# Routing and token-gather stage of the MoE block: buffer placement, PSUM bank rotation, and the order of the one-hot, weight-row and slot-row work

A Trainium2 kernel in raw Bass, reviewed for correctness before it was run.

## The reference

~~~python
import math
import jax, jax.numpy as jnp
from jax import lax
import numpy as np
D_MODEL = 2048
BATCH = 1
SEQ = 256
DEPTH = 1
D_MIX = D_MODEL
D_ATTN = D_MIX // 2
D_SSM = D_MIX - D_ATTN
HEAD_DIM = 64
N_Q_HEADS = D_ATTN // HEAD_DIM
N_KV_HEADS = 2
Q_PER_KV = N_Q_HEADS // N_KV_HEADS
D_KV = N_KV_HEADS * HEAD_DIM
WINDOW = 128
BLOCK = 128
NUM_BUCKETS = 32
MAX_DISTANCE = 128
SSM_GROUP = 16
N_SSM_GROUPS = D_SSM // SSM_GROUP
SSM_STATE = 64
DT_MIN = 0.001
DT_MAX = 0.1
N_EXPERT_GROUPS = 4
EXPERTS_PER_GROUP = 8
TOP_K = 2
D_FF_EXPERT = 512
D_IN_PROJ = D_ATTN + 2 * D_KV + D_SSM
EPS = 1e-6
NEG_INF = -1e30
kernel_name = "hymba_swa_s5_hiermoe_block"
def rmsnorm(x, g):
    x32 = x.astype(jnp.float32)
    y = x32 * lax.rsqrt(jnp.mean(x32 * x32, axis=-1, keepdims=True) + EPS)
    return (y * g.astype(jnp.float32)).astype(x.dtype)
def t5_bucket(n):
    max_exact = NUM_BUCKETS // 2
    nf = jnp.maximum(n, 1).astype(jnp.float32)
    large = max_exact + (jnp.log(nf / max_exact) / math.log(MAX_DISTANCE / max_exact)
                         * (NUM_BUCKETS - max_exact)).astype(jnp.int32)
    large = jnp.minimum(large, NUM_BUCKETS - 1)
    return jnp.where(n < max_exact, n, large)
def band_offsets():
    i = jnp.arange(BLOCK)[:, None]
    j = jnp.arange(2 * BLOCK)[None, :]
    return i + BLOCK - j, j
def t5_block_bias(table):
    dist, _ = band_offsets()
    bias = table[t5_bucket(jnp.maximum(dist, 0))]
    return jnp.transpose(bias, (2, 0, 1)).astype(jnp.float32)
def sliding_window_attention(q, k, v, sinks, bias_table):
    bsz, seq = q.shape[0], q.shape[1]
    nb = seq // BLOCK
    qb = q.reshape(bsz, nb, BLOCK, N_KV_HEADS, Q_PER_KV, HEAD_DIM)
    def band(t):
        prev = jnp.pad(t, ((0, 0), (BLOCK, 0), (0, 0), (0, 0)))[:, :seq]
        prev = prev.reshape(bsz, nb, BLOCK, N_KV_HEADS, HEAD_DIM)
        cur = t.reshape(bsz, nb, BLOCK, N_KV_HEADS, HEAD_DIM)
        return jnp.concatenate([prev, cur], axis=2)
    kb, vb = band(k), band(v)
    scores = jnp.einsum('bnqkgd,bnskd->bnkgqs', qb, kb,
                        preferred_element_type=jnp.float32) * (HEAD_DIM ** -0.5)
    bias = t5_block_bias(bias_table).reshape(N_KV_HEADS, Q_PER_KV, BLOCK, 2 * BLOCK)
    scores = scores + bias
    dist, j = band_offsets()
    kpos = jnp.arange(nb)[:, None, None] * BLOCK - BLOCK + j[None]
    valid = (dist >= 0)[None] & (dist < WINDOW)[None] & (kpos >= 0)
    scores = jnp.where(valid[None, :, None, None], scores, NEG_INF)
    sink = jnp.broadcast_to(sinks.astype(jnp.float32).reshape(N_KV_HEADS, Q_PER_KV, 1, 1),
                            scores.shape[:-1] + (1,))
    probs = jax.nn.softmax(jnp.concatenate([scores, sink], axis=-1), axis=-1)[..., :-1]
    out = jnp.einsum('bnkgqs,bnskd->bnqkgd', probs.astype(vb.dtype), vb)
    return out.reshape(bsz, seq, N_Q_HEADS * HEAD_DIM)
def complex_affine_combine(c1, c2):
    a1r, a1i, b1r, b1i = c1
    a2r, a2i, b2r, b2i = c2
    return (a2r * a1r - a2i * a1i,
            a2r * a1i + a2i * a1r,
            a2r * b1r - a2i * b1i + b2r,
            a2r * b1i + a2i * b1r + b2i)
def s5_mixer(u, lam_re, lam_im, log_dt, b_re, b_im, c_re, c_im, d_skip, w_glu, b_glu):
    f32 = jnp.float32
    bsz, seq = u.shape[0], u.shape[1]
    ug = u.astype(f32).reshape(bsz, seq, N_SSM_GROUPS, SSM_GROUP)
    dt = jnp.exp(log_dt.astype(f32))[:, None]
    lr, li = lam_re.astype(f32), lam_im.astype(f32)
    mag = jnp.exp(lr * dt)
    ar, ai = mag * jnp.cos(li * dt), mag * jnp.sin(li * dt)
    den = lr * lr + li * li
    cr = ((ar - 1.0) * lr + ai * li) / den
    ci = (ai * lr - (ar - 1.0) * li) / den
    bu_r = jnp.einsum('blgh,gph->blgp', ug, b_re.astype(f32))
    bu_i = jnp.einsum('blgh,gph->blgp', ug, b_im.astype(f32))
    br = cr * bu_r - ci * bu_i
    bi = cr * bu_i + ci * bu_r
    a_r = jnp.broadcast_to(ar, br.shape)
    a_i = jnp.broadcast_to(ai, br.shape)
    _, _, xr, xi = lax.associative_scan(complex_affine_combine, (a_r, a_i, br, bi), axis=1)
    y = (jnp.einsum('ghp,blgp->blgh', c_re.astype(f32), xr)
         - jnp.einsum('ghp,blgp->blgh', c_im.astype(f32), xi)
         + d_skip.astype(f32) * ug)
    y = jax.nn.gelu(y.reshape(bsz, seq, D_SSM))
    y = y * jax.nn.sigmoid(y @ w_glu.astype(f32) + b_glu.astype(f32))
    return y.astype(u.dtype)
def hierarchical_moe(h, w_router_group, b_router_group, w_router_expert, b_router_expert,
                     w_gate, w_up, w_down):
    f32 = jnp.float32
    bsz, seq, d = h.shape
    t = h.reshape(bsz * seq, d)
    g_probs = jax.nn.softmax((t @ w_router_group).astype(f32) + b_router_group.astype(f32), axis=-1)
    g_idx = jnp.argmax(g_probs, axis=-1)
    g_gate = jnp.take_along_axis(g_probs, g_idx[:, None], axis=-1)
    e_logits = (jnp.einsum('td,gde->tge', t, w_router_expert).astype(f32)
                + b_router_expert.astype(f32))
    e_sel = jnp.take_along_axis(e_logits, g_idx[:, None, None], axis=1)[:, 0]
    top_vals, top_idx = lax.top_k(e_sel, TOP_K)
    top_w = jax.nn.softmax(top_vals, axis=-1) * g_gate
    expert_w = jnp.sum(jax.nn.one_hot(top_idx, EXPERTS_PER_GROUP, dtype=f32)
                       * top_w[..., None], axis=1)
    group_mask = jax.nn.one_hot(g_idx, N_EXPERT_GROUPS, dtype=f32)
    out = jnp.zeros((bsz * seq, d), f32)
    for g in range(N_EXPERT_GROUPS):
        gate = jnp.einsum('td,edf->tef', t, w_gate[g])
        up = jnp.einsum('td,edf->tef', t, w_up[g])
        wgt = (expert_w * group_mask[:, g:g + 1])[..., None]
        hid = (jax.nn.silu(gate) * up).astype(f32) * wgt
        out = out + jnp.einsum('tef,efd->td', hid.astype(t.dtype), w_down[g],
                               preferred_element_type=f32)
    return out.reshape(bsz, seq, d).astype(h.dtype)
def hybrid_layer(x, rel_bias_table, g_norm_mix, w_in, attn_sinks, lam_re, lam_im, log_dt,
                 ssm_b_re, ssm_b_im, ssm_c_re, ssm_c_im, ssm_d, w_glu, b_glu,
                 g_attn_out, g_ssm_out, w_out, g_norm_ffn, w_router_group, b_router_group,
                 w_router_expert, b_router_expert, w_gate, w_up, w_down):
    bsz, seq, _ = x.shape
    h = rmsnorm(x, g_norm_mix)
    proj = h @ w_in
    q, k, v, u = jnp.split(proj, [D_ATTN, D_ATTN + D_KV, D_ATTN + 2 * D_KV], axis=-1)
    q = q.reshape(bsz, seq, N_Q_HEADS, HEAD_DIM)
    k = k.reshape(bsz, seq, N_KV_HEADS, HEAD_DIM)
    v = v.reshape(bsz, seq, N_KV_HEADS, HEAD_DIM)
    attn = sliding_window_attention(q, k, v, attn_sinks, rel_bias_table)
    ssm = s5_mixer(u, lam_re, lam_im, log_dt, ssm_b_re, ssm_b_im, ssm_c_re, ssm_c_im,
                   ssm_d, w_glu, b_glu)
    mixed = jnp.concatenate([rmsnorm(attn, g_attn_out), rmsnorm(ssm, g_ssm_out)], axis=-1)
    x = x + mixed @ w_out
    x = x + hierarchical_moe(rmsnorm(x, g_norm_ffn), w_router_group, b_router_group,
                             w_router_expert, b_router_expert, w_gate, w_up, w_down)
    return x
def setup_inputs(seed: int = 0) -> dict:
    key = jax.random.key(seed)
    ks = jax.random.split(key, 32)
    f32 = jnp.float32
    nrm = lambda k, shape, scale: jax.random.normal(k, shape, f32) * scale
    L = DEPTH
    G, P, HG = N_SSM_GROUPS, SSM_STATE, SSM_GROUP
    NG, E, F = N_EXPERT_GROUPS, EXPERTS_PER_GROUP, D_FF_EXPERT
    lam_im = (jnp.pi * jnp.arange(P, dtype=f32))[None, None, :] + nrm(ks[6], (L, G, P), 0.01)
    log_dt = jax.random.uniform(ks[7], (L, G), f32, math.log(DT_MIN), math.log(DT_MAX))
    return {
        "x": nrm(ks[0], (BATCH, SEQ, D_MODEL), 1.0),
        "rel_bias_table": nrm(ks[1], (NUM_BUCKETS, N_Q_HEADS), 0.5),
        "g_norm_mix": 1.0 + nrm(ks[2], (L, D_MODEL), 0.02),
        "w_in": nrm(ks[3], (L, D_MODEL, D_IN_PROJ), D_MODEL ** -0.5),
        "attn_sinks": nrm(ks[4], (L, N_Q_HEADS), 0.5),
        "lam_re": -0.5 + nrm(ks[5], (L, G, P), 0.01),
        "lam_im": lam_im,
        "log_dt": log_dt,
        "ssm_b_re": nrm(ks[8], (L, G, P, HG), (2.0 * HG) ** -0.5),
        "ssm_b_im": nrm(ks[9], (L, G, P, HG), (2.0 * HG) ** -0.5),
        "ssm_c_re": nrm(ks[10], (L, G, HG, P), (2.0 * P) ** -0.5),
        "ssm_c_im": nrm(ks[11], (L, G, HG, P), (2.0 * P) ** -0.5),
        "ssm_d": nrm(ks[12], (L, G, HG), 1.0),
        "w_glu": nrm(ks[13], (L, D_SSM, D_SSM), D_SSM ** -0.5),
        "b_glu": nrm(ks[14], (L, D_SSM), 0.02),
        "g_attn_out": 1.0 + nrm(ks[15], (L, D_ATTN), 0.02),
        "g_ssm_out": 1.0 + nrm(ks[16], (L, D_SSM), 0.02),
        "w_out": nrm(ks[17], (L, D_MIX, D_MODEL), D_MIX ** -0.5),
        "g_norm_ffn": 1.0 + nrm(ks[18], (L, D_MODEL), 0.02),
        "w_router_group": nrm(ks[19], (L, D_MODEL, NG), D_MODEL ** -0.5),
        "b_router_group": nrm(ks[20], (L, NG), 0.01),
        "w_router_expert": nrm(ks[21], (L, NG, D_MODEL, E), D_MODEL ** -0.5),
        "b_router_expert": nrm(ks[22], (L, NG, E), 0.01),
        "w_gate": nrm(ks[23], (L, NG, E, D_MODEL, F), D_MODEL ** -0.5),
        "w_up": nrm(ks[24], (L, NG, E, D_MODEL, F), D_MODEL ** -0.5),
        "w_down": nrm(ks[25], (L, NG, E, F, D_MODEL), F ** -0.5),
        "g_final": 1.0 + nrm(ks[26], (D_MODEL,), 0.02),
    }
def reference(x, rel_bias_table, g_norm_mix, w_in, attn_sinks, lam_re, lam_im, log_dt,
              ssm_b_re, ssm_b_im, ssm_c_re, ssm_c_im, ssm_d, w_glu, b_glu,
              g_attn_out, g_ssm_out, w_out, g_norm_ffn, w_router_group, b_router_group,
              w_router_expert, b_router_expert, w_gate, w_up, w_down, g_final):
    for l in range(DEPTH):
        x = hybrid_layer(x, rel_bias_table, g_norm_mix[l], w_in[l], attn_sinks[l],
                         lam_re[l], lam_im[l], log_dt[l], ssm_b_re[l], ssm_b_im[l],
                         ssm_c_re[l], ssm_c_im[l], ssm_d[l], w_glu[l], b_glu[l],
                         g_attn_out[l], g_ssm_out[l], w_out[l], g_norm_ffn[l],
                         w_router_group[l], b_router_group[l], w_router_expert[l],
                         b_router_expert[l], w_gate[l], w_up[l], w_down[l])
    return rmsnorm(x, g_final)
_drawn_inputs = setup_inputs
def setup_inputs(seed=0):
    import zlib
    import numpy as np
    out = dict(_drawn_inputs(seed))
    spreads = {}
    factors = {'attn_sinks': 3.529,
     'lam_re': 8.0,
     'b_glu': 6.556,
     'g_attn_out': 4.316,
     'g_ssm_out': 4.005,
     'g_norm_ffn': 3.786,
     'b_router_group': 4.876,
     'b_router_expert': 7.642,
     'g_final': 2.902}
    for name, (base, spread) in spreads.items():
        noise = np.random.default_rng([zlib.crc32(name.encode()), seed]).standard_normal(out[name].shape)
        drawn = base * np.exp(spread * noise) if base else spread * noise
        out[name] = __import__('jax').numpy.asarray(drawn.astype(out[name].dtype))
    for name, factor in factors.items():
        out[name] = (out[name] * factor).astype(out[name].dtype)
    return out
~~~

## The kernel before

This version passed the check below.

Parts that the change does not touch are left out, as marked.

~~~python
from contextlib import ExitStack
import concourse.bass as bass
from concourse import mybir
F32 = mybir.dt.float32
F32R = mybir.dt.float32r
I32 = mybir.dt.int32
ALU = mybir.AluOpType
ACT = mybir.ActivationFunctionType
AX = mybir.AxisListType.X
P = 128
D, T, TB = 2048, 256, 2
DC = D // P
NH, HD = 16, 64
W = 128
G, SC, NS = 64, 16, 64
NPAIR = G // 2
Q = 4
NCH = T // Q
HP = NPAIR // 2
NE, NG, EG, FF = 32, 4, 8, 512
SLOTS = 2 * T
CAP = 64
XMAX = SLOTS // CAP
PADDED = SLOTS + CAP
RING, SLOT = 6, 4096
PRE = 2
N_WIN, N_GLU, N_OUT = 9, 2, 8
NPRE = N_WIN + N_GLU + N_OUT
EPS = 1e-6
NEG = -1e30
PI = 3.14159265358979
MAGIC = 12582912.0
TWO_PI_HI = 6.28125
TWO_PI_LO = 2 * PI - TWO_PI_HI
# ... lines 35 to 46 left out
def hymba_block(nc, a, out):
    with ExitStack() as ctx:
        def sem(name):
            return ctx.enter_context(nc.semaphore(name))
        with nc.sbuf_tensor("ring_mem", [P, RING * SLOT], F32) as ring_mem, \
                nc.sbuf_tensor("arena", [P, 2 * 9216 + 2 * 4096], F32) as arena:
            pass
        def over(name, floats, dt=F32):
            return ctx.enter_context(nc.sbuf_tensor(name, [P, floats], dt))
# ... lines 56 to 62 left out
        psum = ctx.enter_context(nc.psum_tensor("psum", [P, 8, 512], F32))
        skew = nc.dram_tensor("bias_skew", [NH, P, 384], F32, kind="Internal")
# ... lines 65 to 74 left out
        def small(name, shape, dt=F32):
            return ctx.enter_context(nc.sbuf_tensor(name, [P] + shape, dt))
        ssm_params = ctx.enter_context(nc.sbuf_tensor("ssm_params", [P, 42 * NPAIR], F32))
# ... lines 78 to 107 left out
        BP = (M0 + 2048, BP1)
# ... lines 109 to 117 left out
        cos_t = view(M0 + 16384, [HP, NCH])
        sin_t = view(M0 + 17408, [HP, NCH])
        full_tmp = view(M0 + 10240, [NPAIR, SC])
        h_sorted = view(M0, [DC, PADDED])
        h2 = view(M0 + 9216, [TB, D])
        h2T = view(M0 + 9216 + 4096, [DC, T])
        h2_lo, h2_hi = (parts[:, 4096 * k:4096 * k + 4096].rearrange("p (b n) -> p b n", b=TB) for k in range(2))
        rt = M0 + 9216 + 8192
        wr = view(M0, [DC, NG + NE])
        R1 = M0 + 18432
        x1 = view(R1, [TB, D])
        uT = view(R1, [8, T])
        qT = view(R1 + 2048, [8, T])
        R2 = R1 + 4096
        hT = view(R2, [DC, T])
        mixT = view(R2, [DC, T])
        w_hi, w_lo = ([w_parts[:, SLOT * (2 * k + i):SLOT * (2 * k + i) + SLOT].rearrange("p (c n) -> p c n", c=DC)
                       for k in range(2)] for i in range(2))
        mix_hi, mix_lo = (parts[:, 4096 * i:4096 * i + 4096].rearrange("p (c t) -> p c t", c=DC) for i in range(2))
        x1_squares = view(M0 + 2048, [TB, D])
        sel = view(R2, [TB, SLOTS])
        sel_r = sel_part[:, :].rearrange("p (b n) -> p b n", b=TB)
        selw = view(R2 + 1024, [TB, SLOTS])
        wrow = view(R2 + 3072, [PADDED])
        keep = R2 + 3072 + PADDED
        hs = view(R2, [DC, CAP])
        gated_h = view(R2 + 1024, [FF])
        hid = view(R2 + 1536, [4, CAP])
        wmask = view(R2 + 1792, [CAP])
        g_fin = view(M0 + 9216, [D])
        result = view(M0 + 9216 + 2048, [TB, D])
        slot_row = view(R2 + 2560, [2, T])
        place = view(M0 + 9216 + 6144, [T])
        slot_diag = view(M0 + 1024, [2, TB, P])
        sgate = view(M0 + 4096, [8, T])
        ysq = view(M0 + 6144, [8, T])
        attn_sq = view(M0 + 8192, [8, T])
        ssm = view(R2 + 2048, [8, T])
        ssm_rs = view(M0 + 1024, [T])
        y_first = view(M0 + 7168, [4, T])
        ident, ones = small("ident", [P]), small("ones", [P])
        g_mix, g_ffn = small("g_mix", [DC]), small("g_ffn", [DC])
        g_attn, g_ssm = small("g_attn", [8]), small("g_ssm", [8])
        d_skip, b_glu = small("d_skip", [8]), small("b_glu", [8])
        sinks, b_rt = small("sinks", [NH]), small("b_rt", [NG + NE])
        lam_r, lam_i, dt = param(NPAIR), param(NPAIR), param(NPAIR)
        pw_r, pw_i = param(Q + 1, NPAIR), param(Q + 1, NPAIR)
        rev_r, rev_i = param(Q, NPAIR), param(Q, NPAIR)
        e_r, e_i = param(6, NPAIR), param(6, NPAIR)
        mag, ang, rot, sn, cs, c1, c2, c3, c4 = (param(NPAIR) for _ in range(9))
        y_rows = ssm_params[:, 0:2 * 512].rearrange("p (b n) -> p b n", b=2)
        stat = small("stat", [32])
        mxs, sums, recs, esink = ([small(f"{n}{k}", [2, 2]) for k in range(2)] for n in ("mxs", "sums", "recs", "esink"))
        tok_sq = small("tok_sq", [TB, N_OUT])
        landed = [sem(f"ring{k}_landed") for k in range(RING)]
        consumed = sem("ring_consumed")
        x_in, x_again = [sem("x_in0"), sem("x_in1")], sem("x_again")
        small_in, ssm_in, t5_in = sem("small_in"), sem("ssm_in"), sem("t5_in")
        router_in, gfin_in = sem("router_in"), sem("gfin_in")
        const_ready = sem("const_ready")
        pool_self = sem("pool_self")
        dve, act = sem("dve_self"), sem("act_self")
        x_sq = sem("x_sq")
        h_ready = sem("h_ready")
# ... lines 182 to 194 left out
        probs = sem("probs")
        normed, pt_t, pt_out, pv_mm, pv_out = (sem(n) for n in ("normed", "pt_t", "pt_out", "pv_mm", "pv_out"))
        asq_ready, asq_mm, asq_rt, attn_out = (sem(n) for n in ("asq_ready", "asq_mm", "asq_rt", "attn_out"))
        gelu_in, gelu_out = sem("gelu_in"), sem("gelu_out")
        glu_mm, glu_sig, ssq_ready, ssq_mm, ssq_rt, ssm_out = (sem(n) for n in (
            "glu_mm", "glu_sig", "ssq_ready", "ssq_mm", "ssq_rt", "ssm_out"))
        mix_hi_ready, mix_lo_ready, w_hi_ready, w_lo_ready = (sem(n) for n in (
            "mix_hi_ready", "mix_lo_ready", "w_hi_ready", "w_lo_ready"))
        x1_out, x1_sq, x1_rt, h2_ready = (sem(n) for n in (
            "x1_out", "x1_sq", "x1_rt", "h2_ready"))
        h2_t, h2_out, router_mm = sem("h2_t"), sem("h2_out"), sem("router_mm")
        logit, gexp, eexp = sem("logit"), sem("gexp"), sem("eexp")
        onehot_ready, count_mm, sel_ready, wrow_mm, diag_ready, slots_mm = (sem(n) for n in (
            "onehot_ready", "count_mm", "sel_ready", "wrow_mm", "diag_ready", "slots_mm"))
        gather_act, routed, gather_mm, zeroed = (sem(n) for n in ("gather_act", "routed", "gather_mm", "zeroed"))
        hi_ready, lo_ready = sem("hi_ready"), sem("lo_ready")
        hs_ready, place_ready, mask_ready, silu_ready, gated, hidT_mm, hid_ready = (sem(n) for n in (
            "hs_ready", "place_ready", "mask_ready", "silu_ready", "gated", "hidT_mm", "hid_ready"))
        y_copied, y_copied2, comb_mm, summed = (sem(n) for n in ("y_copied", "y_copied2", "comb_mm", "summed"))
        fin_sq, fin_rt, fin_ready, stored = (sem(n) for n in ("fin_sq", "fin_rt", "fin_ready", "stored"))
        counts = view(keep, [NE])
        base_end = view(keep + 32, [NE])
        xlim = view(keep + 64, [XMAX])
        iota_c = view(keep + 72, [CAP])
        row_of = view(keep + 352, [NE])
        row_of_x = view(keep + 384, [XMAX])
        row_in = view(keep + 392, [1])
        itab = ctx.enter_context(nc.sbuf_tensor("itab", [P, 80], I32))
        base_i, xexp_i, xbase_i, nx_i = itab[:, 0:32], itab[:, 32:40], itab[:, 40:48], itab[:, 48:49]
        rs = lambda o, shape: view(rt + o, shape)
        lg = rs(0, [TB, NG + NE])
        iota_s = view(R2 + 2048, [SLOTS])
        rev_iota = small("rev_iota", [NE])
        iota_e = small("iota_e", [NE])
# ... lines 229 to 236 left out
        g_p = rs(176, [TB, 1])
        w_top = rs(180, [TB, 2])
        one32 = [rs(192 + 64 * k, [TB, NE]) for k in range(2)]
        both = rs(320, [TB, NE])
        slot_e = rs(384, [TB, NE])
        slot_t = rs(448, [TB, 2])
        big = rs(512, [XMAX, NE])
        big2 = rs(768, [XMAX, NE])
        nxt, xcum = rs(456, [NE]), view(keep + 320, [NE])
        prod4 = rs(320, [TB, EG, NG])
        rowf = view(keep + 296, [3, XMAX])
        y_tmp = view(R2 + 3072, [SLOTS])
        iota_e2 = view(keep + 264, [NE])
        tri = view(keep + 136, [P])
        u4v = u4.rearrange("p (c q) t -> p q c t", q=4)
        uTs = uT.rearrange("p c (t s) -> p s c t", s=Q)
        block = ctx.enter_context(nc.Block())
        def glu_rows(k):
            return a["w_glu"].rearrange("(c p) n -> p c n", p=P)[:, :, 512 * k:512 * (k + 1)]
        proj_bank = lambda n: n % 2 if n < 6 else 0
        GLU_BANKS = (0, 1, 4, 5)
        W_IN_COLS = [1280 + 256 * k for k in range(4)] + [1024] + [256 * k for k in range(4)]
        def slot3(k, chunks):
            return ring[k].rearrange("p (c n) -> p c n", c=chunks)
        GATE_A, UP_A, GATE_B, UP_B, DOWN_A, DOWN_B = range(6)
        ring_of = lambda k: (PRE + k) % RING
        def expert_source(k, e):
            e1 = bass.ds(e, 1)
            if k in (GATE_A, GATE_B):
                return a["w_gate"].rearrange("e (p c) f -> e p c f", p=P)[e1, :, 8 * (k == GATE_B):8 * (k == GATE_B) + 8, :]
            if k in (UP_A, UP_B):
                return a["w_up"].rearrange("e (p c) f -> e p c f", p=P)[e1, :, 8 * (k == UP_B):8 * (k == UP_B) + 8, :]
            return a["w_down"].rearrange("e (p c) d -> e p c d", p=P)[e1, :, 2 * (k == DOWN_B):2 * (k == DOWN_B) + 2, :]
        @block.sync
        def _(sp):
            for b in range(TB):
                sp.dma_start(x1[:, b, :], a["x"][P * b:P * (b + 1), :]).then_inc(x_in[b], 16)
            def room(n):
                if n - PRE >= N_WIN + N_GLU:
                    sp.wait_ge(w_lo_ready, 2 * (n - PRE - N_WIN - N_GLU) + 2)
                elif n >= PRE:
                    sp.wait_ge(consumed, n - PRE + 1)
            n = 0
# ... lines 280 to 288 left out
            for k in range(N_OUT):
# ... lines 290 to 293 left out
                if k == 0:
                    sp.wait_ge(gelu_in, 2)
                    sp.wait_ge(sc_mm, 8)
                    for b in range(TB):
                        sp.dma_start(x1[:, b, :], a["x"][P * b:P * (b + 1), :]).then_inc(x_again, 16)
            def fetch(e, block_no, first=False):
                for k in range(RING):
                    if first:
# ... lines 302 to 308 left out
            with sp.Fori(1, NE) as e:
                fetch(e, e)
            sp.wait_ge(routed, 1)
            nx = sp.value_load(nx_i[0:1, :], min_val=0, max_val=XMAX - 1)
            with sp.If(nx > 0):
# ... lines 314 to 321 left out
        def _(pool):
# ... lines 323 to 326 left out
            pool.affine_select(out=ident[:, :], in_=ident[:, :], compare_op=ALU.not_equal, fill=1.0, base=0,
                               pattern=[[-1, P]], channel_multiplier=1).then_inc(const_ready, 1)
            pool.memset(ones[:, :], 1.0).then_inc(const_ready, 1)
            pool.iota(iota_e[:, :], pattern=[[1, NE]], base=0, channel_multiplier=0,
                      allow_small_or_imprecise_dtypes=True).then_inc(const_ready, 1)
            pool.iota(rev_iota[:, :], pattern=[[-1, NE]], base=NE, channel_multiplier=0,
                      allow_small_or_imprecise_dtypes=True).then_inc(const_ready, 1)
            for m in (bbar_r, bbar_i, cp_r, cp_i, bp_r[0], bp_i[0], toep, bp_r[1], bp_i[1]):
                pool.memset(m[:], 0.0).then_inc(const_ready, 1)
# ... lines 336 to 354 left out
            link(pool.memset(tri[:, :], 1.0))
            pool.affine_select(out=tri[:, :], in_=tri[:, :], compare_op=ALU.is_gt, fill=0.0, base=0,
                               pattern=[[1, P]], channel_multiplier=-1).then_inc(const_ready, 1)
            pool.iota(iota_s[:, :], pattern=[[1, SLOTS]], base=0, channel_multiplier=0,
                      allow_small_or_imprecise_dtypes=True).then_inc(logit, 1)
            pool.iota(iota_c[:, :], pattern=[[1, CAP]], base=0, channel_multiplier=0,
                      allow_small_or_imprecise_dtypes=True).then_inc(logit, 1)
            pool.memset(wrow[:, SLOTS:PADDED], 0.0).then_inc(logit, 1)
            pool.wait_ge(router_mm, 1)
            for half in range(2):
                pool.wait_ge(logit, 3 + half)
                pool.iota(row_in[64 * half:64 * half + 64, :], pattern=[[0, 1]], base=0, channel_multiplier=1,
                          allow_small_or_imprecise_dtypes=True).then_inc(logit, 1)
            pool.wait_ge(logit, 5)
            for k in range(4):
                q4 = lambda m: m.rearrange("p b (q c) -> p b q c", c=DC)[:, :, :, 4 * k:4 * k + 4]
                pool.wait_ge(hi_ready, TB)
                pool.tensor_tensor(q4(h2_lo), q4(h2), q4(h2_hi), ALU.subtract).then_inc(lo_ready, 1)
            pool.wait_ge(slots_mm, 1)
            pool.memset(h_sorted[:, :, SLOTS:PADDED], 0.0).then_inc(zeroed, 1)
            pool.wait_ge(gather_mm, DC)
            pool.wait_ge(routed, 1)
            pool.wait_ge(gather_act, DC)
            pool.wait_ge(zeroed, 1)
            def window(base):
                pool.tensor_copy(hs[:, :, :], h_sorted[:, :, bass.ds(base, CAP)]).then_inc(hs_ready, 1)
            pool.memset(gated_h[0:64, :], 0.0).then_inc(zeroed, 1)
            window(pool.value_load(base_i[0:1, 0:1], min_val=0, max_val=SLOTS))
            with pool.Fori(1, NE) as e:
                base = pool.value_load(base_i[0:1, bass.ds(e, 1)], min_val=0, max_val=SLOTS)
                pool.wait_ge(consumed, RING * e + (NPRE + 4 - RING))
                window(base)
            nx = pool.value_load(nx_i[0:1, :], min_val=0, max_val=XMAX - 1)
            with pool.If(nx > 0):
                with pool.Fori(0, nx) as j:
                    base = pool.value_load(xbase_i[0:1, bass.ds(j, 1)], min_val=0, max_val=SLOTS)
                    pool.wait_ge(consumed, RING * j + (NPRE + 4 + RING * (NE - 1)))
                    window(base)
        @block.scalar
        def _(sc):
# ... lines 395 to 399 left out
            sc.dma_start(onehot[0:33, :], a["onehot"]).then_inc(t5_in, 16)
            for name, tile in (("g_mix", g_mix), ("g_ffn", g_ffn), ("g_attn", g_attn), ("g_ssm", g_ssm),
                               ("d_skip", d_skip), ("b_glu", b_glu)):
                sc.dma_start(tile[:, :], a[name]).then_inc(small_in, 16)
# ... lines 404 to 418 left out
            for c in (c for c in range(DC) if c // 2 % 2 == 0):
                sc.wait_ge(hT_t, c // 2 + 1)
                nc_s.activation(hT[:, c, :], psum[:, c // 2, T * (c % 2):T * (c % 2) + T], ACT.Copy, scale=g_mix[:, c:c + 1]).then_inc(hT_ready, 1)
            sc.wait_ge(row_done, 1)
            nc_s.copy(bias_row[0:NH, :], psum[0:NH, 7, 0:384]).then_inc(row_out, 1)
# ... lines 424 to 428 left out
            nc_s.activation(sn[:, :], ang[:, :], ACT.Sin).then_inc(ssm_sin, 1)
            nc_s.activation(cs[:, :], ang[:, :], ACT.Sin, scale=0.5).then_inc(ssm_sin, 1)
            for n in range(4):
                sc.wait_ge(consumed, n + 1)
# ... lines 433 to 538 left out
            for k in range(N_OUT):
# ... lines 540 to 542 left out
                for b in range(TB):
                    cols = slice(256 * k, 256 * (k + 1))
                    nc_s.activation(x1_squares[:, b, cols], x1[:, b, cols], ACT.Square, accum_out=tok_sq[:, b, k:k + 1]).then_inc(x1_sq, 1)
            sc.wait_ge(x1_rt, 1)
            nc_s.activation(stat[:, 20:22], stat[:, 18:20], ACT.Sqrt).then_inc(x1_sq, 1)
            for c in (c for c in range(DC) if c // 2 % 2 == 0):
                sc.wait_ge(h2_t, c // 2 + 1)
                nc_s.activation(h2T[:, c, :], psum[:, c // 2, T * (c % 2):T * (c % 2) + T], ACT.Copy, scale=g_ffn[:, c:c + 1]).then_inc(h2_out, 1)
            sc.wait_ge(router_mm, 1)
            for b in range(TB):
                nc_s.copy(h2_hi[:, b, :], h2[:, b, :]).then_inc(hi_ready, 1)
            sc.wait_ge(eexp, 1)
            nc_s.activation(gl_exp[:, :, :], gl_exp[:, :, :], ACT.Exp).then_inc(gexp, 1)
            nc_s.activation(m_diff[:, :, :], m_diff[:, :, :], ACT.Exp).then_inc(gexp, 1)
            for c in range(DC):
                sc.wait_ge(gather_mm, c + 1)
                nc_s.activation(h_sorted[:, c, 0:SLOTS], psum[:, (c + 5) % 8, :], ACT.Copy, scale=g_ffn[:, c:c + 1]).then_inc(gather_act, 1)
            sc.wait_ge(gather_mm, DC)
            sc.dma_start(g_fin[:, :], a["g_final"].partition_broadcast(P)).then_inc(gfin_in, 16)
            def expert(block_no):
                sc.wait_ge(consumed, RING * block_no + (NPRE + 4))
                nc_s.activation(gated_h[64:128, :], psum[0:64, 0, :], ACT.Silu).then_inc(silu_ready, 1)
                sc.wait_ge(consumed, RING * block_no + (NPRE + 6))
                nc_s.copy(y_rows[:, 0, :], psum[:, 2, :]).then_inc(y_copied, 1)
            with sc.Fori(0, NE) as e:
                expert(e)
            sc.wait_ge(routed, 1)
            nx = sc.value_load(nx_i[0:1, :], min_val=0, max_val=XMAX - 1)
            with sc.If(nx > 0):
                with sc.Fori(0, nx) as j:
# ... lines 573 to 579 left out
        def _(v):
# ... lines 581 to 584 left out
            TT, TS, STT = nv.tensor_tensor, nv.tensor_scalar, nv.scalar_tensor_tensor
            v.wait_ge(t5_in, 32)
            nv.memset(table[32:33, :], NEG).then_inc(table_ready, 1)
            v.wait_ge(x_sq, 2)
            TS(stat[:, 2:4], stat[:, 0:2], 1.0 / D, EPS, ALU.mult, ALU.add).then_inc(h_ready, 1)
            v.wait_ge(x_sq, 3)
            link(nv.reciprocal(stat[:, 6:8], stat[:, 4:6]))
            for b in range(TB):
                TS(x1[:, b, :], x1[:, b, :], stat[:, 6 + b:7 + b], None, ALU.mult).then_inc(h_ready, 1)
            v.wait_ge(small_in, 16 * 8)
            for c in (c for c in range(DC) if c // 2 % 2 == 1):
                v.wait_ge(hT_t, c // 2 + 1)
                TS(hT[:, c, :], psum[:, c // 2, T * (c % 2):T * (c % 2) + T], g_mix[:, c:c + 1], None, ALU.mult).then_inc(hT_ready, 1)
            v.wait_ge(dt_ready, 1)
            TT(mag[:, :], lam_r[:, :], dt[:, :], ALU.mult).then_inc(ssm_mag, 1)
# ... lines 600 to 603 left out
            link(STT(ang[:, :], c1[:, :], -TWO_PI_LO, ang[:, :], ALU.mult, ALU.add))
            TS(ang[:, :], ang[:, :], 3.1415925, -3.1415925, ALU.min, ALU.max).then_inc(ang_ready, 1)
            v.wait_ge(ssm_sin, 2)
            v.wait_ge(ssm_mag, 2)
# ... lines 608 to 676 left out
            def output_matrix(half, g):
# ... lines 678 to 689 left out
                link(TT(o_i, cr, pi, ALU.mult))
                STT(o_i, o_i, -1.0, tmp, ALU.mult, ALU.subtract).then_inc(cp_ready, 1)
            def turn_tables(half):
                js = slice(HP * half, HP * half + HP)
# ... lines 694 to 738 left out
            def maxima(b):
# ... lines 740 to 753 left out
                link(TT(esink[b % 2][:, :, :], sk, m2[:, :, :], ALU.subtract))
                TS(m2[:, :, :], m2[:, :, :], -1.0, None, ALU.mult).then_inc(sc_ready, 1)
            def normalise(b):
                s2, a2, r2 = scores[b % 3], sums[b % 2], recs[b % 2]
# ... lines 758 to 760 left out
                for h in range(2):
                    TS(s2[:, h, 0:W], s2[:, h, 0:W], r2[:, h, 0:1], None, ALU.mult).then_inc(normed, 1)
                    TS(s2[:, h, W:3 * W], s2[:, h, W:3 * W], r2[:, h, 1:2], None, ALU.mult).then_inc(normed, 1)
            def skip(half):
                v.wait_ge(y_out, 16 * (half + 1))
# ... lines 766 to 800 left out
            v.wait_ge(asq_mm, 1)
            TS(attn_rs[:, :], psum[:, 6, 0:T], 1.0 / (NH * HD), EPS, ALU.mult, ALU.add).then_inc(asq_mm, 1)
            v.wait_ge(asq_rt, 1)
            link(nv.reciprocal(attn_rs[:, :], attn_rs[:, :]))
            for c in range(8):
                STT(mixT[:, c, :], attnT[:, c, :], g_attn[:, c:c + 1], attn_rs[:, :], ALU.mult, ALU.mult).then_inc(attn_out, 1)
            def mix_rest(c0, n, count):
                v.wait_ge(mix_hi_ready, count)
# ... lines 809 to 825 left out
            v.wait_ge(ssq_mm, 1)
            TS(ssm_rs[:, :], psum[:, 7, 0:T], 1.0 / (G * SC), EPS, ALU.mult, ALU.add).then_inc(ssq_mm, 1)
            v.wait_ge(glu_mm, 8)
            v.wait_ge(ssq_rt, 1)
            link(nv.reciprocal(ssm_rs[:, :], ssm_rs[:, :]))
            for c in range(8):
                STT(mixT[:, 8 + c, :], sgate[:, c, :], g_ssm[:, c:c + 1], ssm_rs[:, :], ALU.mult, ALU.mult).then_inc(ssm_out, 1)
            for i in range(4):
                mix_rest(8 + 2 * i, 2, 3 + i)
# ... lines 835 to 843 left out
            link(nv.tensor_reduce(stat[:, 16:18], tok_sq[:, :, :], AX, ALU.add))
            TS(stat[:, 18:20], stat[:, 16:18], 1.0 / D, EPS, ALU.mult, ALU.add).then_inc(x1_rt, 1)
            v.wait_ge(x1_sq, TB * N_OUT + 1)
            link(nv.reciprocal(stat[:, 22:24], stat[:, 20:22]))
            for b in range(TB):
                TS(h2[:, b, :], x1[:, b, :], stat[:, 22 + b:23 + b], None, ALU.mult).then_inc(h2_ready, 1)
            for c in (c for c in range(DC) if c // 2 % 2 == 1):
                v.wait_ge(h2_t, c // 2 + 1)
                TS(h2T[:, c, :], psum[:, c // 2, T * (c % 2):T * (c % 2) + T], g_ffn[:, c:c + 1], None, ALU.mult).then_inc(h2_out, 1)
            v.wait_ge(router_mm, 1)
            link(TT(lg[:, :, :], psum[:, 0, 0:TB * 36].rearrange("p (b n) -> p b n", b=TB), bcast(b_rt[:, :], 1, TB), ALU.add))
# ... lines 855 to 866 left out
            first_max(k_one[0][:, :, :], e_sel[:, :, :], m_top[:, :, 0], t_b[:, :, :], EG)
            link(STT(e_sel[:, :, :], k_one[0][:, :, :], NEG, e_sel[:, :, :], ALU.mult, ALU.add))
            first_max(k_one[1][:, :, :], e_sel[:, :, :], m_top[:, :, 1], t_b[:, :, :], EG)
            TT(m_diff[:, :, 0], m_top[:, :, 1], m_top[:, :, 0], ALU.subtract).then_inc(eexp, 1)
            for k in range(2):
                link(TT(one32[k].rearrange("p b (g e) -> p b g e", g=NG), bcast(g_one[:, :, :], 3, EG),
                        bcast(k_one[k][:, :, :], 2, NG), ALU.mult))
            TT(both[:, :, :], one32[0][:, :, :], one32[1][:, :, :], ALU.add).then_inc(onehot_ready, 1)
            v.wait_ge(gexp, 2)
            link(nv.tensor_reduce(g_p[:, :, 0], gl_exp[:, :, :], AX, ALU.add))
            link(nv.reciprocal(g_p[:, :, :], g_p[:, :, :]))
            link(TS(w_top[:, :, 0], m_diff[:, :, 0], 1.0, None, ALU.add))
            link(nv.reciprocal(w_top[:, :, 0], w_top[:, :, 0]))
            link(TT(w_top[:, :, 0], w_top[:, :, 0], g_p[:, :, 0], ALU.mult))
            link(TT(w_top[:, :, 1], w_top[:, :, 0], m_diff[:, :, 0], ALU.mult))
            v.wait_ge(count_mm, 1)
            v.wait_ge(logit, 5)
            link(nv.tensor_copy(counts[:, :], psum[:, 1, 0:NE]))
            link(nv.tensor_tensor_scan(base_end[:, :], ones[:, 0:NE], counts[:, :], 0.0, ALU.mult, ALU.add))
            link(TT(nxt[:, :], base_end[:, :], counts[:, :], ALU.subtract))
            link(nv.tensor_copy(base_i[:, :], nxt[:, :]))
            link(TT(slot_e[:, :, :], psum[:, 1, 64:64 + TB * NE].rearrange("p (b e) -> p b e", b=TB), bcast(nxt[:, :], 1, TB), ALU.add))
            for k in range(2):
                link(TT(one32[k][:, :, :], one32[k][:, :, :], slot_e[:, :, :], ALU.mult))
                link(nv.tensor_reduce(slot_t[:, :, k], one32[k][:, :, :], AX, ALU.add))
            for k in range(2):
                for b in range(TB):
                    TS(slot_diag[:, k, b, :], ident[:, :], slot_t[:, b, k:k + 1], None, ALU.mult).then_inc(diag_ready, 1)
            for b in range(TB):
                link(TS(sel[:, b, :], iota_s[:, :], slot_t[:, b, 0:1], None, ALU.is_equal))
                link(TS(selw[:, b, :], iota_s[:, :], slot_t[:, b, 1:2], None, ALU.is_equal))
                sw = y_tmp[:, :]
                link(TS(sw, sel[:, b, :], w_top[:, b, 0:1], None, ALU.mult))
                link(TT(sel_r[:, b, :], sel[:, b, :], selw[:, b, :], ALU.add))
                STT(selw[:, b, :], selw[:, b, :], w_top[:, b, 1:2], sw, ALU.mult, ALU.add).then_inc(sel_ready, 1)
            b0 = big[:, 0, :]
            link(TS(xcum[:, :], counts[:, :], float(CAP), None, ALU.is_gt))
            for m in (2, 3):
                link(TS(b0, counts[:, :], float(m * CAP), None, ALU.is_gt))
                link(TT(xcum[:, :], xcum[:, :], b0, ALU.add))
            ends = big[:, 1, :]
            link(nv.tensor_tensor_scan(ends, ones[:, 0:NE], xcum[:, :], 0.0, ALU.mult, ALU.add))
            link(nv.tensor_copy(nx_i[:, :], ends[:, NE - 1:NE]))
            link(nv.tensor_copy(iota_e2[:, :], ends))
            link(TT(xcum[:, :], ends, xcum[:, :], ALU.subtract))
            jrow = bcast(iota_e[:, 0:XMAX], 2, NE)
            link(TT(big[:, :, :], bcast(xcum[:, :], 1, XMAX), jrow, ALU.is_le))
# ... lines 914 to 918 left out
            link(TT(big2[:, :, :], jrow, bcast(xcum[:, :], 1, XMAX), ALU.subtract))
            link(TS(big2[:, :, :], big2[:, :, :], float(CAP), float(CAP), ALU.mult, ALU.add))
            link(TT(big2[:, :, :], big2[:, :, :], big[:, :, :], ALU.mult))
            link(nv.tensor_reduce(rowf[:, 1, :], big2[:, :, :], AX, ALU.add))
# ... lines 923 to 928 left out
            link(nv.tensor_copy(xbase_i[:, :], rowf[:, 2, :]))
            v.wait_ge(wrow_mm, 1)
            link(nv.tensor_copy(wrow[:, 0:SLOTS], psum[:, 2, :]))
            link(TS(row_of[:, :], nxt[:, :], row_in[:, :], None, ALU.add))
            link(TS(row_of_x[:, :], rowf[:, 2, :], row_in[:, :], None, ALU.add))
            v.wait_ge(slots_mm, 1)
            nv.tensor_copy(slot_row[:, :, :], psum[:, 3, :].rearrange("p (k t) -> p k t", k=2)).then_inc(routed, 1)
            v.wait_ge(gather_mm, DC)
            v.wait_ge(zeroed, 2)
            v.wait_ge(routed, 1)
            def expert(block_no, base, limit, row):
                TS(place[:, :], slot_row[:, 0, :], row, None, ALU.is_equal).then_inc(place_ready, 1)
                v.wait_ge(place_ready, 2 * block_no + 1)
                STT(place[:, :], slot_row[:, 1, :], row, place[:, :], ALU.is_equal, ALU.add).then_inc(place_ready, 1)
                STT(wmask[:, :], iota_c[:, :], limit, wrow[:, bass.ds(base, CAP)], ALU.is_lt, ALU.mult).then_inc(mask_ready, 1)
                v.wait_ge(silu_ready, block_no + 1)
                TT(gated_h[64:128, :], psum[64:128, 0, :], gated_h[64:128, :], ALU.mult).then_inc(gated, 1)
                v.wait_ge(hidT_mm, block_no + 1)
                v.wait_ge(mask_ready, block_no + 1)
# ... lines 948 to 964 left out
            for b in range(TB):
                v.wait_ge(fin_sq, 2 * b + 1)
                TS(stat[:, 26 + b:27 + b], stat[:, 24 + b:25 + b], 1.0 / D, EPS, ALU.mult, ALU.add).then_inc(fin_rt, 1)
                v.wait_ge(fin_sq, 2 * b + 2)
                link(nv.reciprocal(stat[:, 30 + b:31 + b], stat[:, 28 + b:29 + b]))
                if b == 0:
                    v.wait_ge(gfin_in, 16)
                STT(result[:, b, :], x1[:, b, :], stat[:, 30 + b:31 + b], g_fin[:, :], ALU.mult, ALU.mult).then_inc(fin_ready, 1)
        @block.tensor
        def _(pe):
            mm, tr = nc.tensor.matmul, nc.tensor.transpose
            pe.wait_ge(table_ready, 1)
            mm(psum[0:NH, 7, 0:384], table[0:33, :], onehot[0:33, :], start=True, stop=True).then_inc(row_done, 1)
            pe.wait_ge(const_ready, 2)
            pe.wait_ge(h_ready, 3)
# ... lines 980 to 1174 left out
                for k in range(DC):
                    last = mm(psum[:, 0, 36 * b:36 * b + 36], h2T[:, k, P * b:P * b + P], wr[:, k, :],
                              start=(k == 0), stop=(k == DC - 1))
            last.then_inc(router_mm, 1)
            pe.wait_ge(onehot_ready, 1)
            pe.wait_ge(const_ready, 14)
            mm(psum[:, 1, 0:NE], ones[:, :], both[:, 0, :], start=True, stop=False)
            mm(psum[:, 1, 0:NE], ones[:, :], both[:, 1, :], start=False, stop=True)
            mm(psum[:, 1, 64:64 + NE], tri[:, :], both[:, 0, :], start=True, stop=True)
            mm(psum[:, 1, 96:96 + NE], tri[:, :], both[:, 1, :], start=True, stop=False)
            mm(psum[:, 1, 96:96 + NE], ones[:, :], both[:, 0, :], start=False, stop=True).then_inc(count_mm, 1)
            pe.wait_ge(sel_ready, 2)
            mm(psum[:, 2, :], ones[:, :], selw[:, 0, :], start=True, stop=False)
            mm(psum[:, 2, :], ones[:, :], selw[:, 1, :], start=False, stop=True).then_inc(wrow_mm, 1)
            pe.wait_ge(diag_ready, 4)
            for k in range(2):
                for b in range(TB):
                    last = mm(psum[:, 3, T * k + P * b:T * k + P * b + P], ones[:, :], slot_diag[:, k, b, :], start=True, stop=True)
            last.then_inc(slots_mm, 1)
            pe.wait_ge(hi_ready, TB)
            h2_split = [m.rearrange("p b (q c) -> p b c q", c=DC) for m in (h2_hi, h2_lo)]
            for c in range(DC):
                if c % 4 == 0:
                    pe.wait_ge(lo_ready, c // 4 + 1)
                if c >= 8:
                    pe.wait_ge(gather_act, c - 7)
                elif c == 4:
                    pe.wait_ge(routed, 1)
                for k, m in enumerate(h2_split):
                    for b in range(TB):
                        last = mm(psum[:, (c + 5) % 8, :], m[:, b, c, :], sel_r[:, b, :], start=(k == b == 0), stop=(k == b == 1))
                last.then_inc(gather_mm, 1)
            pe.wait_ge(gather_act, DC)
            pe.wait_ge(routed, 1)
            pe.wait_ge(zeroed, 1)
            def expert(block_no, base):
                def weights(k):
                    pre = 16 * len([m for m in range(NPRE) if m % PRE == ring_of(k)]) if ring_of(k) < PRE else 0
                    pe.wait_ge(landed[ring_of(k)], 16 * block_no + (pre + 16))
                    return ring[ring_of(k)]
                pe.wait_ge(hs_ready, block_no + 1)
                for half, (kg, ku) in enumerate(((GATE_A, UP_A), (GATE_B, UP_B))):
                    wg = weights(kg).rearrange("p (c n) -> p c n", c=8)
                    wu = weights(ku).rearrange("p (c n) -> p c n", c=8)
                    for c in range(8):
                        st, sp_ = half == 0 and c == 0, half == 1 and c == 7
                        g = mm(psum[0:64, 0, :], hs[:, 8 * half + c, :], wg[:, c, :], start=st, stop=sp_)
                        u = mm(psum[64:128, 0, :], hs[:, 8 * half + c, :], wu[:, c, :], start=st, stop=sp_)
                    g.then_inc(consumed, 1)
                    u.then_inc(consumed, 1)
                pe.wait_ge(gated, block_no + 1)
                gv = gated_h[:, :].rearrange("p (q c) -> p c q", c=4)
                for c in range(4):
                    last = tr(psum[:, 1, P * c:P * c + P], gv[:, c, :], ident[:, :])
# ... lines 1229 to 1240 left out
                for b in range(TB):
                    for n in range(4):
# ... lines 1243 to 1245 left out
                        mm(psum[:, 4 + n, :], place[ps, P * b:P * b + P], y_rows[ps, n // 2, :],
                           start=True, stop=True).then_inc(comb_mm, 1)
            with pe.Fori(0, NE) as e:
                base = pe.value_load(base_i[0:1, bass.ds(e, 1)], min_val=0, max_val=SLOTS)
# ... lines 1250 to 1269 left out
def kernel(**inputs):
# ... lines 1271 to 1296 left out
    for name, v in arrays.items():
        v = np.ascontiguousarray(v)
        feed[f"in_{name}"] = v
        aps[name] = nc.dram_tensor(f"in_{name}", v.shape, mybir.dt.from_np(v.dtype), kind="ExternalInput").ap()
    out = nc.dram_tensor("out_block", (T, D), F32, kind="ExternalOutput").ap()
# ... lines 1302 to 1305 left out
~~~

## The change

The change starts the token gather as soon as the 0/1 selection matrix exists, without first waiting for the weight row and the slot row. The selection matrix gets its own signal. The weight-row and slot-row matmuls move to the middle of the gather, which rotates over six PSUM banks so that banks 2 and 3 stay free for them. The expert window `hs` moves to the routing scratch and `slot_diag` to the old SSM parameters, so Pool can zero the padding early and copy the first expert's window in four pieces while ScalarE is still evacuating the gather.

~~~diff
--- before.py
+++ after.py
@@ -139,17 +139,16 @@
         sel_r = sel_part[:, :].rearrange("p (b n) -> p b n", b=TB)
         selw = view(R2 + 1024, [TB, SLOTS])
         wrow = view(R2 + 3072, [PADDED])
         keep = R2 + 3072 + PADDED
-        hs = view(R2, [DC, CAP])
+        hs = view(rt, [DC, CAP])
         gated_h = view(R2 + 1024, [FF])
         hid = view(R2 + 1536, [4, CAP])
         wmask = view(R2 + 1792, [CAP])
         g_fin = view(M0 + 9216, [D])
         result = view(M0 + 9216 + 2048, [TB, D])
         slot_row = view(R2 + 2560, [2, T])
         place = view(M0 + 9216 + 6144, [T])
-        slot_diag = view(M0 + 1024, [2, TB, P])
         sgate = view(M0 + 4096, [8, T])
         ysq = view(M0 + 6144, [8, T])
         attn_sq = view(M0 + 8192, [8, T])
         ssm = view(R2 + 2048, [8, T])
@@ -165,8 +164,9 @@
         rev_r, rev_i = param(Q, NPAIR), param(Q, NPAIR)
         e_r, e_i = param(6, NPAIR), param(6, NPAIR)
         mag, ang, rot, sn, cs, c1, c2, c3, c4 = (param(NPAIR) for _ in range(9))
         y_rows = ssm_params[:, 0:2 * 512].rearrange("p (b n) -> p b n", b=2)
+        slot_diag = ssm_params[:, 0:512].rearrange("p (k b n) -> p k b n", k=2, b=TB)
         stat = small("stat", [32])
         mxs, sums, recs, esink = ([small(f"{n}{k}", [2, 2]) for k in range(2)] for n in ("mxs", "sums", "recs", "esink"))
         tok_sq = small("tok_sq", [TB, N_OUT])
         landed = [sem(f"ring{k}_landed") for k in range(RING)]
@@ -203,10 +203,10 @@
         x1_out, x1_sq, x1_rt, h2_ready = (sem(n) for n in (
             "x1_out", "x1_sq", "x1_rt", "h2_ready"))
         h2_t, h2_out, router_mm = sem("h2_t"), sem("h2_out"), sem("router_mm")
         logit, gexp, eexp = sem("logit"), sem("gexp"), sem("eexp")
-        onehot_ready, count_mm, sel_ready, wrow_mm, diag_ready, slots_mm = (sem(n) for n in (
-            "onehot_ready", "count_mm", "sel_ready", "wrow_mm", "diag_ready", "slots_mm"))
+        onehot_ready, count_mm, sel_ready, selw_ready, wrow_mm, diag_ready, slots_mm = (sem(n) for n in (
+            "onehot_ready", "count_mm", "sel_ready", "selw_ready", "wrow_mm", "diag_ready", "slots_mm"))
         gather_act, routed, gather_mm, zeroed = (sem(n) for n in ("gather_act", "routed", "gather_mm", "zeroed"))
         hi_ready, lo_ready = sem("hi_ready"), sem("lo_ready")
         hs_ready, place_ready, mask_ready, silu_ready, gated, hidT_mm, hid_ready = (sem(n) for n in (
             "hs_ready", "place_ready", "mask_ready", "silu_ready", "gated", "hidT_mm", "hid_ready"))
@@ -254,8 +254,9 @@
         def glu_rows(k):
             return a["w_glu"].rearrange("(c p) n -> p c n", p=P)[:, :, 512 * k:512 * (k + 1)]
         proj_bank = lambda n: n % 2 if n < 6 else 0
         GLU_BANKS = (0, 1, 4, 5)
+        GATHER_BANKS = (4, 5, 6, 7, 0, 1)
         W_IN_COLS = [1280 + 256 * k for k in range(4)] + [1024] + [256 * k for k in range(4)]
         def slot3(k, chunks):
             return ring[k].rearrange("p (c n) -> p c n", c=chunks)
         GATE_A, UP_A, GATE_B, UP_B, DOWN_A, DOWN_B = range(6)
@@ -369,18 +370,20 @@
             for k in range(4):
                 q4 = lambda m: m.rearrange("p b (q c) -> p b q c", c=DC)[:, :, :, 4 * k:4 * k + 4]
                 pool.wait_ge(hi_ready, TB)
                 pool.tensor_tensor(q4(h2_lo), q4(h2), q4(h2_hi), ALU.subtract).then_inc(lo_ready, 1)
-            pool.wait_ge(slots_mm, 1)
             pool.memset(h_sorted[:, :, SLOTS:PADDED], 0.0).then_inc(zeroed, 1)
-            pool.wait_ge(gather_mm, DC)
             pool.wait_ge(routed, 1)
-            pool.wait_ge(gather_act, DC)
+            pool.memset(gated_h[0:64, :], 0.0).then_inc(zeroed, 1)
             pool.wait_ge(zeroed, 1)
             def window(base):
                 pool.tensor_copy(hs[:, :, :], h_sorted[:, :, bass.ds(base, CAP)]).then_inc(hs_ready, 1)
-            pool.memset(gated_h[0:64, :], 0.0).then_inc(zeroed, 1)
-            window(pool.value_load(base_i[0:1, 0:1], min_val=0, max_val=SLOTS))
+            base = pool.value_load(base_i[0:1, 0:1], min_val=0, max_val=SLOTS)
+            for k in range(4):
+                cs4 = slice(4 * k, 4 * k + 4)
+                pool.wait_ge(gather_act, 4 * k + 4)
+                last = pool.tensor_copy(hs[:, cs4, :], h_sorted[:, cs4, bass.ds(base, CAP)])
+            last.then_inc(hs_ready, 1)
             with pool.Fori(1, NE) as e:
                 base = pool.value_load(base_i[0:1, bass.ds(e, 1)], min_val=0, max_val=SLOTS)
                 pool.wait_ge(consumed, RING * e + (NPRE + 4 - RING))
                 window(base)
@@ -555,9 +558,9 @@
             nc_s.activation(gl_exp[:, :, :], gl_exp[:, :, :], ACT.Exp).then_inc(gexp, 1)
             nc_s.activation(m_diff[:, :, :], m_diff[:, :, :], ACT.Exp).then_inc(gexp, 1)
             for c in range(DC):
                 sc.wait_ge(gather_mm, c + 1)
-                nc_s.activation(h_sorted[:, c, 0:SLOTS], psum[:, (c + 5) % 8, :], ACT.Copy, scale=g_ffn[:, c:c + 1]).then_inc(gather_act, 1)
+                nc_s.activation(h_sorted[:, c, 0:SLOTS], psum[:, GATHER_BANKS[c % 6], :], ACT.Copy, scale=g_ffn[:, c:c + 1]).then_inc(gather_act, 1)
             sc.wait_ge(gather_mm, DC)
             sc.dma_start(g_fin[:, :], a["g_final"].partition_broadcast(P)).then_inc(gfin_in, 16)
             def expert(block_no):
                 sc.wait_ge(consumed, RING * block_no + (NPRE + 4))
@@ -888,18 +891,21 @@
             link(TT(slot_e[:, :, :], psum[:, 1, 64:64 + TB * NE].rearrange("p (b e) -> p b e", b=TB), bcast(nxt[:, :], 1, TB), ALU.add))
             for k in range(2):
                 link(TT(one32[k][:, :, :], one32[k][:, :, :], slot_e[:, :, :], ALU.mult))
                 link(nv.tensor_reduce(slot_t[:, :, k], one32[k][:, :, :], AX, ALU.add))
+            for b in range(TB):
+                link(TS(sel[:, b, :], iota_s[:, :], slot_t[:, b, 0:1], None, ALU.is_equal))
+            for b in range(TB):
+                STT(sel_r[:, b, :], iota_s[:, :], slot_t[:, b, 1:2], sel[:, b, :], ALU.is_equal, ALU.add).then_inc(sel_ready, 1)
+            for b in range(TB):
+                if b > 0:
+                    v.wait_ge(selw_ready, b)
+                link(TS(y_tmp[:, :], iota_s[:, :], slot_t[:, b, 0:1], w_top[:, b, 0:1], ALU.is_equal, ALU.mult))
+                link(TS(selw[:, b, :], iota_s[:, :], slot_t[:, b, 1:2], w_top[:, b, 1:2], ALU.is_equal, ALU.mult))
+                TT(selw[:, b, :], selw[:, b, :], y_tmp[:, :], ALU.add).then_inc(selw_ready, 1)
             for k in range(2):
                 for b in range(TB):
                     TS(slot_diag[:, k, b, :], ident[:, :], slot_t[:, b, k:k + 1], None, ALU.mult).then_inc(diag_ready, 1)
-            for b in range(TB):
-                link(TS(sel[:, b, :], iota_s[:, :], slot_t[:, b, 0:1], None, ALU.is_equal))
-                link(TS(selw[:, b, :], iota_s[:, :], slot_t[:, b, 1:2], None, ALU.is_equal))
-                sw = y_tmp[:, :]
-                link(TS(sw, sel[:, b, :], w_top[:, b, 0:1], None, ALU.mult))
-                link(TT(sel_r[:, b, :], sel[:, b, :], selw[:, b, :], ALU.add))
-                STT(selw[:, b, :], selw[:, b, :], w_top[:, b, 1:2], sw, ALU.mult, ALU.add).then_inc(sel_ready, 1)
             b0 = big[:, 0, :]
             link(TS(xcum[:, :], counts[:, :], float(CAP), None, ALU.is_gt))
             for m in (2, 3):
                 link(TS(b0, counts[:, :], float(m * CAP), None, ALU.is_gt))
@@ -1183,28 +1189,29 @@
             mm(psum[:, 1, 64:64 + NE], tri[:, :], both[:, 0, :], start=True, stop=True)
             mm(psum[:, 1, 96:96 + NE], tri[:, :], both[:, 1, :], start=True, stop=False)
             mm(psum[:, 1, 96:96 + NE], ones[:, :], both[:, 0, :], start=False, stop=True).then_inc(count_mm, 1)
             pe.wait_ge(sel_ready, 2)
-            mm(psum[:, 2, :], ones[:, :], selw[:, 0, :], start=True, stop=False)
-            mm(psum[:, 2, :], ones[:, :], selw[:, 1, :], start=False, stop=True).then_inc(wrow_mm, 1)
-            pe.wait_ge(diag_ready, 4)
-            for k in range(2):
-                for b in range(TB):
-                    last = mm(psum[:, 3, T * k + P * b:T * k + P * b + P], ones[:, :], slot_diag[:, k, b, :], start=True, stop=True)
-            last.then_inc(slots_mm, 1)
             pe.wait_ge(hi_ready, TB)
             h2_split = [m.rearrange("p b (q c) -> p b c q", c=DC) for m in (h2_hi, h2_lo)]
             for c in range(DC):
                 if c % 4 == 0:
                     pe.wait_ge(lo_ready, c // 4 + 1)
-                if c >= 8:
-                    pe.wait_ge(gather_act, c - 7)
-                elif c == 4:
-                    pe.wait_ge(routed, 1)
+                if c >= 6:
+                    pe.wait_ge(gather_act, c - 5)
                 for k, m in enumerate(h2_split):
                     for b in range(TB):
-                        last = mm(psum[:, (c + 5) % 8, :], m[:, b, c, :], sel_r[:, b, :], start=(k == b == 0), stop=(k == b == 1))
+                        last = mm(psum[:, GATHER_BANKS[c % 6], :], m[:, b, c, :], sel_r[:, b, :], start=(k == b == 0), stop=(k == b == 1))
                 last.then_inc(gather_mm, 1)
+                if c == 7:
+                    pe.wait_ge(selw_ready, 2)
+                    mm(psum[:, 2, :], ones[:, :], selw[:, 0, :], start=True, stop=False)
+                    mm(psum[:, 2, :], ones[:, :], selw[:, 1, :], start=False, stop=True).then_inc(wrow_mm, 1)
+                    pe.wait_ge(diag_ready, 4)
+                    for k in range(2):
+                        for b in range(TB):
+                            last = mm(psum[:, 3, T * k + P * b:T * k + P * b + P], ones[:, :], slot_diag[:, k, b, :],
+                                      start=True, stop=True)
+                    last.then_inc(slots_mm, 1)
             pe.wait_ge(gather_act, DC)
             pe.wait_ge(routed, 1)
             pe.wait_ge(zeroed, 1)
             def expert(block_no, base):
~~~

## The check

The check is the build for the chip, then a run in the instruction-level simulator with its race detector on. The run must end, and the outputs must be finite and agree with the reference within bounds. The ways it can end:

A. it passes
B. a data race: two accesses to the same memory (SBUF, PSUM or DRAM) that nothing orders, a PSUM bank conflict among them
C. a semaphore race: a wait that different increments can meet, or an increment or clear that is not ordered with a wait and can change what the wait sees
D. deadlock or hang: instructions wait on each other for ever, whether the build finds the cycle, the simulator stops, or the run times out
E. NaN or inf turns up in an output or on the way
F. wrong values: finite, but they differ from the reference by more than the check allows
G. a read of memory that was never written or still holds another tile's data, or an access out of bounds
H. the build refuses the kernel: no space, an operand or instruction that the hardware rules do not allow, or a check of the builder such as low-precision accumulation
I. the chip stops the program with an error

## The review, before the run

**`hs` at `rt`.** It spans arena 17408 to 18432: 16·64 = 1024 floats, ending exactly at `R1`, so `x1` is untouched. The space held `lg`, `one32`, `both`, `slot_e`, `slot_t`, `nxt`, `big` and `big2`.
- Pool writes `hs` only after `pool.wait_ge(routed, 1)`, and `routed` comes from the last vector routing instruction.
- The unlinked readers of `slot_t` (the `sel_r` STTs and the `slot_diag` TSs) feed `sel_ready` and `diag_ready`. PE waits on both before `slots_mm`, and the vector engine waits on `slots_mm` before it raises `routed`.
- PE's reads of `both` end at `count_mm`; ScalarE's work in this area ends at `gexp`. The vector engine waited on both.
- Expert-phase values (`counts`, `row_of`, `row_of_x`, `xlim`) live in `keep`.

**`slot_diag` in `ssm_params[:, 0:512]`.** This covers `lam`, `dt`, `pw` and part of `rev`, all finished well before the router. `y_rows` reuses the columns only after `consumed` counts that follow `slots_mm` on PE.

**Early pad memset of `h_sorted`.** The old wait on `slots_mm` protected `slot_diag` at M0+1024, which has left. `wr` is finished at `router_mm`, and `x1_squares` earlier. The pad columns 512..575 never meet ScalarE's 0..511, and those accesses were already concurrent before.

**`gated_h` memset.** It overlaps `selw[0]`. PE's last read of `selw` is `wrow_mm`, which precedes `routed`. `sel_part` cannot overlap `selw`: the old code wrote `sel_r[b]` and then still read `selw[b]`.

**`sel` and `sel_r`.** They may share bytes. The new code reads `sel` only in the STT that makes `sel_r` and rebuilds the weighted row from `iota_s`, so an in-place write is harmless.

**`y_tmp`.** For b=1, `v.wait_ge(selw_ready, b)` orders its rewrite after the b=0 TT. The `wrow` copy lands on the same bytes, but follows `wrow_mm`, which needed `selw_ready` 2.

**PSUM banks.** Chunks c = 0..15 use 4,5,6,7,0,1,4,5,6,7,0,1,4,5,6,7.
- Reuse waits for `gather_act` ≥ c−5: c=6 needs 1, the copy of c=0 out of bank 4.
- The vector reads of bank 0 (`lg`) and bank 1 (`counts`, `slot_e`) are linked before `sel_ready`.
- Banks 2 and 3 are written after c=7 and next touched by PE in the experts, behind `pe.wait_ge(routed, 1)`.

**Deadlock.** PE at c=7 waits on `selw_ready` and `diag_ready`. The vector engine reaches both without needing any gather result. PE has needed only `gather_act` 2 by then, and ScalarE's only prior waits there are `router_mm` and `eexp`. Pool raises all four `lo_ready` counts before waiting on `routed`. No cycle.

**Counts.** `sel_ready` 2, `selw_ready` 2, `diag_ready` 4, `zeroed` 2, and one `hs_ready` for block 0. Pool's `zeroed` ≥ 1 now has two increments ahead of it, but both come from Pool in order, like PE's `lo_ready` ≥ 1 against four Pool increments.

**Window pieces.** Piece k reads chunks 4k..4k+3 after `gather_act` ≥ 4k+4. Rows still being written are later chunks.

**Operands.** `TS` with two pointer scalars uses two fp32 [P,1] values; the Trainium skill's VectorE page asks only that they share a dtype. The STT form matches the one already used for `place`. The arithmetic is the same: 0/1 sums, and w0 and w1 at the two slots.

**Least trusted place.** `last.then_inc(hs_ready, 1)`: the first three Pool copies signal nothing, while nearly every other Pool, Vector and Scalar instruction here signals for itself. PE reads all of `hs` on that single count. The skill's GPSIMD page says each core serves its share in instruction order and completion needs all eight cores, so the fourth completion implies the first three. A detector that credits only the signalling instruction would report a race.

Chances: A 0.78, B 0.10, C 0.03, D 0.02, E 0.01, F 0.02, G 0.02, H 0.02, I 0.00.
Forecast: A.

## The result

The version passed the check.

## Which parts matter

Each of these was run through the same check:

- the change without its part at lines 381 to 559 (from `pool.memset(gated_h[0:64, :], 0.0).then_inc(zeroed, 1)`) of the kernel before: failed with a data race ("PsumBankConflict: PSUM bank conflict (core 0): Activation READ(psum) and the earlier PE WRITE(psum) both use PSUM bank 5, partitions 0-31, and nothing orders them: the earlier instruction is PE instruction #1659 and engine Activation is only synchronized with PE instructions through #1658. Two engines may not access one 2048-byte PSUM bank within the same 32-partition quadrant at the same time, reads included and whether or not their bytes overlap (here partitions 0-127 on PE and 0-127 on Activation): the bank is one single-ported RAM per partition and t")
- the change without its part at lines 1187 to 1207 (from `mm(psum[:, 2, :], ones[:, :], selw[:, 0, :], start=True, stop=False)`) of the kernel before: failed with a data race ("RaceCondition: Single-core race (core 0) / WRITE(arena) without proper synchronization with prior op READ(arena) which is PE instruction #1655, but this WRITE is only synchronized with PE instructions through #1654. / Prior Instruction I-4037 :  PE Matmult wait:S[sel_ready]>=2 out=[dt.float32@psum_set+1024:[[4096, 128], [1, 512]]] in=[dt.float32@arena_set+23552:[[26624, 128], [1, 512]], dt.float32@ones_set:[[128, 128], [1, 128]]] start_tensor_calc=True stop_tensor_calc=False tile_size=(128, 128) tile_position=(0, 0) ")

## Why

**One bank list on both sides.** PE writes `psum[:, GATHER_BANKS[c % 6], :]` and ScalarE reads the same expression after `sc.wait_ge(gather_mm, c + 1)`.

A bank returns after six chunks, so `pe.wait_ge(gather_act, c - 5)` is the right distance. Chunk 6 needs one evacuation, and that is chunk 0's, both in bank 4.

The first left-out run shows the slip. ScalarE kept `(c + 5) % 8`, and the run failed with a bank conflict on bank 5. With that index ScalarE's chunk 0 reads bank 5, while the new PE order puts chunk 1 there, and ScalarE has waited only for chunk 0. The later six-deep waits do not help, because the two sides disagree about which bank holds which chunk.

That part also carried some of the Pool changes (the piecewise window copy and the removal of the old `gated_h` memset), but the reported failure concerns only the banks.

**`sel_ready` now means less.** It is raised by the STT that writes `sel_r`, before `selw` is built. The weight row therefore needs its own signal, and PE waits `pe.wait_ge(selw_ready, 2)` before reading `selw`.

The second left-out run kept the old PE order. The matmul printed in the tool text carries `wait:S[sel_ready]>=2` and reads arena offset 23552, which is `selw[:, 0, :]` at R2 + 1024. A later arena write was not ordered after that read. The text does not name the writing engine; the vector instructions that now build `selw` after `sel_ready` fit. Even with that race ignored, PE would have read a row not yet made.

**Banks 2 and 3.** The gather never uses them, so the weight and slot rows can be formed after chunk 7 while ScalarE evacuates elsewhere. The old order waited for `routed` at chunk 4, because chunks 5 and 6 went to banks 2 and 3.

There is no cycle. The vector engine reaches `selw_ready` and `diag_ready` without any gather result, and PE has needed only `gather_act` 2 by chunk 7.

**`slot_diag` had to move.** At M0 + 1024 it covered 1024 to 1535. `h_sorted` chunk 1 is written at 576 to 1087 and chunk 2 at 1152 to 1663. ScalarE may now write those before the slot matmuls run. The old place could have been overwritten while still needed (not run). The new place is `ssm_params[:, 0:512]`, whose next use, `y_rows`, follows PE work that comes after `slots_mm`.

**`hs` at `rt`.** It ends at `R1` exactly (17408 + 1024 = 18432). Pool writes it after `pool.wait_ge(routed, 1)`, and `routed` is raised by the last vector routing instruction, after that engine waited for `slots_mm`. So the routing scratch is dead by then.

`hs` can now be filled while PE is still gathering with `sel_r`. Its old place at R2 was that of `sel`. Whether `sel_r` shares those bytes is not visible, so it is not settled whether the old place would have raced (not run).

**Window in four pieces.** Each copy of four chunks waits for `gather_act` of 4k + 4. Only the last raises `hs_ready`, which keeps one count per block. The check accepted the chain of three unsignalled Pool copies. A piece with a smaller wait could read chunks not yet evacuated (not run).

**What the evidence does not settle.** The two runs pin down that ScalarE must read the banks PE writes, and the split of `sel_ready`. The reuse wait, the moves of `hs` and `slot_diag`, the early memsets and the piecewise copy rest on the code and on the pass alone.

## On a chip

The pass shows that the race detector reported nothing in this run, on the paths it executed; it does not show timing, and no chip run is shown. The Trainium skill's PSUM page says the hardware does not arbitrate when two engines meet in one bank and quadrant but raises an error and can return wrong data, so the bank ordering matters there as well. That the last Pool copy's signal covers the three before it rests on the GPSIMD page's account of each core taking its share in order.

## The review in hindsight

The forecast was right. What decided it was the count of banks and waits: "Reuse waits for `gather_act` ≥ c−5: c=6 needs 1, the copy of c=0 out of bank 4", together with the deadlock walk showing that the vector engine reaches `selw_ready` and `diag_ready` without a gather result. The first left-out run confirms that the bank agreement carries weight.

Two places were thin. The review listed the counts of `sel_ready` and `selw_ready` and noted in passing that `wrow_mm` needed `selw_ready` 2, but did not say outright that `sel_ready` had changed its meaning; the second left-out run fails exactly there.

It also tied the `slot_diag` move only to the pad memset. The diff shows a second reason: ScalarE's writes of chunks 1 and 2 overlap the old range 1024 to 1535, and they no longer follow the slot matmuls, which now come after chunk 7.

The place it trusted least, the single `hs_ready` after four Pool copies, caused no complaint in the full version. Neither left-out run tests it separately.

## What to carry to other kernels

When a PSUM rotation changes, check that the writer and the reader agree on the bank of every chunk, that the wait before a bank is reused covers the evacuation of the chunk one rotation earlier, and that other users of those banks are ordered too; here a change of the bank index on one side alone gave a bank conflict. When a signal is moved earlier because it now covers less, list every reader that waited on it and give those that need the rest a signal of their own. Leaving the old PE order behind the narrowed `sel_ready` gave a data race.
